# A change to a kernel

A Trainium2 kernel in raw Bass. Each change is traced through the code before it is run; then its result is given, and at the end why.

## The inputs

From the reference program:

~~~python
D_MODEL = 2048
BATCH = 1
SEQ = 256
DEPTH = 1
HEAD_DIM = 128
NSA_HEADS = 8
NSA_KV_HEADS = 2
CMP_LEN = 32
CMP_STRIDE = 16
CMP_HIDDEN = 2 * HEAD_DIM
SEL_BLOCK = 64
SEL_TOP_N = 16
NSA_WINDOW = 512
NSA_Q_CHUNK = 64
SWA_HEADS = 8
SWA_KV_HEADS = 2
SWA_WINDOW = 128
MOBA_HEADS = 8
MOBA_KV_HEADS = 2
MOBA_BLOCK = 256
MOBA_TOP_K = 3
MOBA_Q_CHUNK = 16
BAND_BLOCK = 128
N_BUCKETS = 32
BUCKET_MAX_DIST = 128
TOTAL_HEADS = NSA_HEADS + SWA_HEADS + MOBA_HEADS
N_BRANCHES = 3
MIX_WIDTH = NSA_HEADS * HEAD_DIM
D_FF = 4 * D_MODEL
RMS_EPS = 1e-6
NEG_INF = -1e30
FORCE_SCORE = 1e30
TINY = 1e-30
SPLIT_POINTS = tuple(int(v) for v in np.cumsum(SPLIT_SIZES)[:-1])
D_IN = sum(SPLIT_SIZES)
DEPTH_2 = 2
CHUNK = 64
Q_BLOCK = 128
NORM_EPS = 1e-6
A_HEADS = 8
A_HEAD_DIM = 128
IDX_HEADS = 16
IDX_DIM = 64
TOPK_MAX = 256
POOL_WINDOWS = (2, 4, 8, 16)
POOL_GROUP = 256
POOL_WIDTH = POOL_GROUP * len(POOL_WINDOWS)
C_HEADS = 8
Q_LORA = 512
KV_LORA = 256
QK_NOPE = 128
QK_ROPE = 64
def setup_inputs(seed=0):
    out = dict(first_inputs(seed))
    for name, value in second_inputs(seed + 1).items():
        if name != "x":
            out[name + "_2"] = value
    return out
def setup_inputs(seed=0):
    import zlib
    import numpy as np
    out = dict(_drawn_inputs(seed))
    spreads = {}
    factors = {'swa_sinks': 4.01,
     'norm_mix': 3.519,
     'q_norm_g_2': 8.0,
     'kv_norm_g_2': 4.335,
     'lru_ba_2': 200.0,
     'lru_bx_2': 153.408,
     'lru_conv_b_2': 64.0,
     'lru_wa_2': 35.768,
     'lru_lambda_2': 26.432,
     'lru_conv_w_2': 8.0,
     'lru_wx_2': 8.0}
    for name, (base, spread) in spreads.items():
        noise = np.random.default_rng([zlib.crc32(name.encode()), seed]).standard_normal(out[name].shape)
        drawn = base * np.exp(spread * noise) if base else spread * noise
        out[name] = jnp.asarray(drawn.astype(out[name].dtype))
    for name, factor in factors.items():
        out[name] = (out[name] * factor).astype(out[name].dtype)
    return out
~~~

## The kernel

This version passes the check below. Parts that the changes do not touch are left out, as marked.

~~~python
from contextlib import ExitStack
import numpy as np
import concourse.bass as bass
from concourse import mybir
F32 = mybir.dt.float32
F32R = mybir.dt.float32r
I32 = mybir.dt.int32
ALU = mybir.AluOpType
ACT = mybir.ActivationFunctionType
AX = mybir.AxisListType.X
P = 128
TOK = 256
# ... lines 13 to 18 left out
RING = 8
SPLIT = 4
CHUNK = 1024
A_TAIL = 268
AB_TAIL = 368
BW = 512
NCH = 8
# ... lines 26 to 54 left out
def shape_tables():
# ... lines 56 to 70 left out
    k1, k0 = np.arange(256)[None, :], np.arange(128)[None, :]
    ok = np.concatenate([k1 < ((P + i) // 64 + 1) * 64, k0 < (i // 64 + 1) * 64], 1)
# ... lines 73 to 85 left out
def build_program(nc, d):
    with ExitStack() as ctx:
        def sb(name, shape, dt=F32):
            return ctx.enter_context(nc.sbuf_tensor(name, shape, dt))
        def sem(name):
            return ctx.enter_context(nc.semaphore(name))
        xres = sb("xres", [P, 2, D])
        rows_guard = [nc.sbuf_tensor("l_rows", [P, 2, KT * TOK], F32), nc.sbuf_tensor("m_rows", [P, 2, KT * TOK], F32)]
        l_rows, m_rows = [g.__enter__() for g in rows_guard]
        for g in reversed(rows_guard):
# ... lines 96 to 104 stand in the diff
        cx_guard = [nc.sbuf_tensor("cx_hi", [P, 8, TOK], F32R), nc.sbuf_tensor("cx_lo", [P, 8, TOK], F32R)]
        cx = tuple(g.__enter__() for g in cx_guard)
        for g in reversed(cx_guard):
            g.__exit__(None, None, None)
        late = sb("late", [P, 4096])
        main = sb("main", [P, 11136])
        ps = ctx.enter_context(nc.psum_tensor("ps", [P, 8, 512], F32))
# ... lines 112 to 120 left out
        raw_in = [sem(f"raw_in{i}") for i in range(RING)]
        hi_done, lo_done, chunk_used = sem("hi_done"), sem("lo_done"), sem("chunk_used")
# ... lines 123 to 142 left out
        ST = {n: st[:, 2 * i:2 * i + 2] for i, n in enumerate(
# ... lines 144 to 167 left out
        cst = sb("cst", [P, 48 + 16 + 32 + 240 + 30 + 256 + 8])
# ... lines 169 to 189 left out
        hg = view(late, 2264, 2, 2, 30)
        rel4 = late[:, 2384:2416]
        hgr = main[0:30, T0:T0 + 512]
        cwin = [main[:, T0 + 480 * j:T0 + 480 * (j + 1)] for j in range(4)]
        ch = tuple(m[:, 0:8, :].rearrange("p a b -> p (a b)")[:, 0:1920].rearrange("p (s l c) -> p s l c", s=2, l=32) for m in mh)
        def wait(eng, s, v):
            if not isinstance(v, int) or v > 0:
# ... lines 197 to 232 stand in the diff
                    xl = lhs[1][:, kt, tt * P:(tt + 1) * P]
                    o = out[:, tt, :]
                    nc.tensor.matmul(o, xh, hi[:, j, :], start=first and j == 0, stop=False)
                    nc.tensor.matmul(o, xh, lo[:, j, :], start=False, stop=False)
                    m = nc.tensor.matmul(o, xl, hi[:, j, :], start=False, stop=last and j == len(kts) - 1)
            m.then_inc(chunk_used, 1)
        def mm_block(pe, q, u, par, lhs, k0=0, nch=NCH, kt0=0, w=BW, hook=None, need=None, turns=None,
                     hook_at=1, each=None, turn_at=1):
            if turns is not None:
                turns(0)
            wait(pe, acc_free, u - 1)
            for c in range(nch):
                if turns is not None:
# ... lines 246 to 251 left out
                elif need is not None and c % 2 == 0:
                    pe.wait_ge(need[0], need[1] + c // 2 + 1)
                mm_chunk(pe, q, k0 + c, lhs, (kt0 + 2 * c, kt0 + 2 * c + 1), acc(par, w), c == 0, c == nch - 1, w)
                if c == hook_at and hook is not None:
                    hook()
                if each is not None:
                    each(c)
        def turn(pe, t, rows, ready, n=4):
            pe.wait_ge(*ready)
            wait(pe, lhs_ready, t)
# ... lines 262 to 265 left out
        def turn_hi(act, t, dst, gain=None, n=4):
            act.wait_ge(tp_done, t + 1)
            if gain is None:
                i = nc.scalar.activation(dst[0], tp4, ACT.Copy)
            else:
                for j in range(n):
                    i = nc.scalar.activation(dst[0][:, j, :], tp4[:, j, :], ACT.Copy, scale=gain[:, j:j + 1])
# ... lines 273 to 275 left out
        def turn_lo(dve, t, dst, gain=None, n=4):
            if gain is None or n < 4:
                dve.wait_ge(thi_done, t + 1)
            if gain is None:
# ... lines 280 to 306 left out
        def units_a():
            us = []
            for h in range(HEADS):
# ... lines 310 to 312 left out
                for b, (kc, vcol) in enumerate(((1536, 1792), (2048, 2304))):
# ... lines 314 to 329 left out
        def pe_attend(pe, us, n0, e0, g0, T, between=None):
            for i in range(len(us) + 4):
                if i < len(us) and (us[i].new_q or us[i].new_k):
                    u, e = us[i], e0 + turned_by(us, i) - 1
                    wait(pe, at_qk, e + 1 - len(T["bt"]))
                    src = [(j, a) for j, a in enumerate(u.q) if u.new_q] + [(2 + j, a) for j, a in enumerate(u.k) if u.new_k]
# ... lines 336 to 339 left out
                if 0 <= j < len(us):
# ... lines 341 to 343 left out
                    wait(pe, at_l, n + 1 - len(T["bs"]))
                    sc = ps[:, bank(T, "bs", n), :]
                    w1, w0 = u.w
                    for o, tt, w in ((sc[:, 0:w1], 1, w1), (sc[:, w1:w1 + w0], 0, w0)):
                        m = nc.tensor.matmul(o, qs[:, tt * P:(tt + 1) * P], kt[:, 0:w], start=True, stop=u.rope is None)
                        if u.rope is not None:
# ... lines 350 to 352 left out
                if 0 <= j < len(us):
                    u, n = us[j], n0 + j
                    pe.wait_ge(at_p, n + 1)
                    wait(pe, at_ptc, n + 1 - len(T["bp"]))
# ... lines 357 to 364 left out
                if 0 <= j < len(us):
# ... lines 366 to 368 left out
                    if u.first:
                        wait(pe, at_o, g + 1 - len(T["bo"]))
# ... lines 371 to 377 left out
        def act_attend(act, us, n0, e0, g0, T, between=None):
            ends = [j for j, u in enumerate(us) if u.last]
            for i in range(len(us) + out_lag(T)):
# ... lines 381 to 393 left out
                if i < len(us) and (us[i].new_q or us[i].new_k):
# ... lines 395 to 397 left out
                    wait(act, at_s, n0 + (before[-1] if before else 0))
# ... lines 399 to 403 left out
                if 0 <= j < len(us) and us[j].last:
                    u, g = us[j], g0 + ends.index(j)
                    act.wait_ge(at_pv, n0 + j + 1)
                    nc.scalar.activation(u.out[0], ps[:, bank(T, "bo", g), 0:TOK], ACT.Copy).then_inc(at_ohi, 1)
        def dve_attend(dve, us, n0, g0, T, chain, between=None):
            ends = [j for j, u in enumerate(us) if u.last]
            for i in range(len(us) + out_lag(T)):
# ... lines 411 to 426 left out
                if 0 <= j < len(us):
# ... lines 428 to 431 left out
                    wait(dve, at_pt, n - 2)
# ... lines 433 to 437 left out
                    if u.sink is not None:
# ... lines 439 to 441 left out
                if between is not None:
                    between(i)
                j = i - 3
                if 0 <= j < len(us):
                    u, n = us[j], n0 + j
                    dve.wait_ge(at_pt, n + 1)
                    wait(dve, at_pv, n - 1)
# ... lines 449 to 457 left out
        def pool_attend(pool, us, n0, T):
            for j, u in enumerate(us):
# ... lines 460 to 496 left out
        pos_i, pos_f, freq_sb = sb("pos_i", [P, 2], I32), main[:, 10688:10690], main[:, 10690:10722]
# ... lines 498 to 511 left out
        O2, O4, O6 = 2, 4, 6
        UP_CHUNKS = (2, 4, 6, 7, 8, 9, 10)
        Q_AB, Q_ABO, Q_F0, Q_CD, Q_UP, Q_CDO, Q_F1 = 68, 79, 83, 107, 113, 114, 118
# ... lines 515 to 531 left out
        AB_BLOCKS = [(AB_KI + AB_TAIL * j, AB_TAIL) for j in range(3)] + [(AB_QI + BW * j, BW) for j in range(2)]
        AB_BLOCKS += [(BW * j, BW) for j in range(6)]
        AB_POOL = 5
        CD_BLOCKS = ((832, 512), (1344, 512), (1856, 512), (2368, 512), (0, 512), (512, 320))
        CD_LRU = 4
        A_BLOCKS = ((1024, BW), (0, BW), (512, BW), (1536, BW), (2048, A_TAIL), (2048 + A_TAIL, A_TAIL))
        BOTH, LAST = "ASASASASASASASA", "AAASAAASAA"
        A_ORDER = [(b, c) for b in (0, 1) for c in range(NCH)]
        for b, plan in ((2, BOTH), (3, BOTH), (4, LAST)):
# ... lines 541 to 546 stand in the diff
        AMID_A, AMID_B, AMID_C = (4, 1, 32), (36, 1, 48), (4, 2, 24)
        OUT_ORDER = [(b, 1) for b in (1, 2, 3)] + [(0, 1), (0, 0)] + [(b, 0) for b in (1, 2, 3)]
        OUT_PARTS, OUT_ENDS = 12, (20, 24, 28, 32)
        AMID_OUT = (0, 1, OUT_PARTS)
        def amid(plan, i):
            return min(plan[2], plan[0] + plan[1] * (i + 1))
        def split_to(plan, i):
            return amid(plan, i - 1) + SPLIT
        block = ctx.enter_context(nc.Block())
        @block.sync
        def _(sp):
            def load_x(j):
                sp.dma_start(xres[:, :, BW * j:BW * (j + 1)],
                             d["x"][:, BW * j:BW * (j + 1)].rearrange("(t p) n -> p t n", p=P)).then_inc(x_in[j], 16)
            sp.dma_start(ident[:], d["ident"]).then_inc(head_in, 16)
            load_x(0)
            sp.dma_start(pk[:], d["pack"]).then_inc(head_in, 16)
            c, w = A_BLOCKS[0]
            for k in range(NCH):
                load_block(sp, 0, wi, 2 * P * k, c, width=w, nch=1, k0=k)
                if k < 3:
                    load_x(k + 1)
            for k in range(NCH, len(A_ORDER)):
                b, c = A_ORDER[k]
                if b is None:
                    rows = d["cmp_w1"][c // NCH][4 * P * (c % NCH):4 * P * (c % NCH + 1), :]
                    load_chunk(sp, 0, k, rows.rearrange("(k p) n -> p k n", p=P))
                else:
                    col, w = A_BLOCKS[b]
                    load_block(sp, 0, wi, 2 * P * c, col, width=w, nch=1, k0=k)
            for b in range(6):
                load_block(sp, Q_B + b, wi, 0, A_COLS + GATE_COLS + BW * b)
            for m in range(3):
                with sp.Fori(1, 3) as i:
                    q = Q_M + 6 * m - 3 + 3 * i
                    for e in range(2):
                        load_block(sp, q, wi, 0, MERGE0 + D * m + BW * (e - 2) + 2 * BW * i, k0=12 * e)
                        load_block(sp, q, d["w_branch"][m], 0, BW * (e - 2) + 2 * BW * i, nch=4, k0=12 * e + 8)
            for b in range(4):
                load_block(sp, Q_O + b, d["w_out"], 0, BW * b)
            with sp.Fori(0, 4) as g:
                for b in range(4):
                    load_block(sp, Q_MLP + b + 8 * g, d["w_mlp_in"], 0, BW * b + D * g)
                w_down = d["w_mlp_out"][bass.ds(D * g, D), :]
                for b in range(4):
                    load_block(sp, Q_MLP + 4 + b + 8 * g, w_down, 0, BW * b)
            wab = d["ab_w_in"]
            for b, (c, w) in enumerate(AB_BLOCKS):
                o = 0 if b < AB_POOL else O2
                if b == AB_POOL:
                    for x in range(2):
                        load_chunk(sp, Q_AB + b, x, d["pool_w"][BW * x:BW * (x + 1), :].rearrange("(k p) n -> p k n", p=P))
                    load_block(sp, Q_AB + b, wab, 0, c, width=w, k0=o, nch=6)
                    for x in range(2):
                        sp.wait_ge(pool_pe, x + 1)
                        load_block(sp, Q_AB + b, wab, 256 * (6 + x), c, width=w, k0=o + 6 + x, nch=1)
                else:
                    load_block(sp, Q_AB + b, wab, 0, c, width=w, k0=o)
            def load_out(q, o, w):
                for n, (b, h) in enumerate(OUT_ORDER):
                    load_block(sp, q, w, 1024 * h, BW * b, k0=o + 4 * n, nch=4)
            def load_ffn(q, o, layer):
                up, down = d["ffn_up"][layer], d["ffn_down"][layer]
                for g in range(2):
                    with sp.Fori(0, 4) as j:
                        load_block(sp, q + 12 * g + 2 * j, up, 0, D * g + BW * j, k0=o)
                        load_block(sp, q + 12 * g + 1 + 2 * j, up, 0, FF2 + D * g + BW * j, k0=o)
                    for b in range(4):
                        load_block(sp, q + 12 * g + 8 + b, down, D * g, BW * b, k0=o)
            load_out(Q_ABO, O2, d["ab_w_out"])
            load_ffn(Q_F0, O2, 0)
            wcd = d["cd_w_in"]
            for b, (c, w) in enumerate(CD_BLOCKS):
                if b == CD_LRU:
                    for x, name in enumerate(("lru_wa", "lru_wx")):
                        load_chunk(sp, Q_CD + b, O2 + x, d[name].rearrange("(n p) c -> p n c", p=P))
                    load_block(sp, Q_CD + b, wcd, 0, c, width=w, k0=O4, nch=6)
                    for x in range(2):
                        sp.wait_ge(lru_pe, 2 * x + 2)
                        load_block(sp, Q_CD + b, wcd, 256 * (6 + x), c, width=w, k0=O4 + 6 + x, nch=1)
                else:
                    load_block(sp, Q_CD + b, wcd, 0, c, width=w, k0=O2 if b < CD_LRU else O4)
            for c in range(6):
                load_chunk(sp, Q_UP, O4 + c, d["w_q_up"][:, 256 * c:256 * (c + 1)].rearrange("(k p) n -> p k n", p=P))
            for c in range(4):
                load_chunk(sp, Q_UP, O4 + 6 + c, d["w_kv_up"][:, BW * c:BW * (c + 1)].rearrange("(k p) n -> p k n", p=P))
            load_out(Q_CDO, O6, d["cd_w_out"])
            load_ffn(Q_F1, O6, 1)
            for b in range(4):
                sp.wait_ge(out_ready, b + 1)
                sp.dma_start(d["out"][:, BW * b:BW * (b + 1)].rearrange("(t p) n -> p t n", p=P),
                             xres[:, :, BW * b:BW * (b + 1)]).then_inc(out_st, 16)
            sp.wait_ge(out_st, 64)
        @block.gpsimd
        def _(pool):
# ... lines 642 to 671 left out
            pool.sem_inc(merged, 1)
# ... lines 673 to 681 left out
            pool.wait_ge(chunk_used, 8 * Q_O)
# ... lines 683 to 726 left out
        def _(pe):
            pe.wait_ge(head_in, 32)
            def turn_x(j):
                turn(pe, j, xres[:, :, BW * j:BW * (j + 1)], (x_in[j], 16))
            mm_block(pe, 0, 0, 0, lh, need=(lhs_ready, 0), turns=turn_x, turn_at=0)
            def turn_cmp():
                turn(pe, T_CMP, zA[:, :, 1024:1536], (acc_free, 1))
            mm_block(pe, 1, 1, 1, lh, hook=turn_cmp)
            def cmp_chunk(n, k):
                s, c = n // NCH, n % NCH
# ... lines 737 to 744 stand in the diff
                    nc.tensor.matmul(o, ch[0][:, s, l, :], whi[:, j, :], start=l == 0, stop=False)
                    nc.tensor.matmul(o, ch[0][:, s, l, :], wlo[:, j, :], start=False, stop=False)
                    m = nc.tensor.matmul(o, ch[1][:, s, l, :], whi[:, j, :], start=False, stop=l == CMP_LEN - 1)
                m.then_inc(chunk_used, 1)
            for k in range(2 * NCH, A_END[4]):
                b, c = A_ORDER[k]
                if b is None:
                    cmp_chunk(c, k)
                else:
                    if c == 0:
                        pe.wait_ge(acc_free, b - 1)
                    w = A_BLOCKS[b][1]
                    mm_chunk(pe, 0, k, lh, (2 * c, 2 * c + 1), acc(b % 2, w), c == 0, c == NCH - 1, w)
                if (b, c) == (3, NCH - 1):
# ... lines 759 to 782 left out
            mm_block(pe, 7, 5, 1, lh, w=A_BLOCKS[5][1], each=cmp_end)
# ... lines 784 to 807 left out
            for n in (2, 3):
                mm_block(pe, Q_M + 3, U_M + 2 * n, 0, lh, k0=12 * (n - 2))
                mm_block(pe, Q_M + 3, U_M + 2 * n + 1, 1, mh, k0=12 * (n - 2) + 8, nch=4)
            with pe.Fori(0, 2) as i:
                for e in range(2):
                    q, u = Q_M + 6 + 3 * i, U_M + 8 + 2 * e + 4 * i
                    mm_block(pe, q, u, 0, lh, k0=12 * e)
                    mm_block(pe, q, u + 1, 1, mh, k0=12 * e + 8, nch=4, kt0=8)
            for n in range(4):
# ... lines 817 to 821 left out
                mm_block(pe, q, u, 0, lh, k0=12 * (n % 2), hook=hook)
                if n == 0:
                    pe.wait_ge(at_o, G_END)
                mm_block(pe, q, u + 1, 1, cx, k0=12 * (n % 2) + 8, nch=4)
# ... lines 826 to 856 left out
            def pool_product(b):
                pe.wait_ge(pool_dve, 1 + 3 * b)
                pe.wait_ge(raw_in[b], 16 * (Q_AB + AB_POOL + 1))
# ... lines 860 to 862 left out
                for j in range(4):
# ... lines 864 to 868 left out
                    if (b, j) == (0, 0):
                        m.then_inc(chunk_used, 2)
                m.then_inc(pool_pe, 1)
            def index_step(p):
# ... lines 873 to 879 left out
                if p < IDX_HEADS // 2:
                    wait(pe, ix_q, p)
# ... lines 882 to 884 left out
                if p > 0:
                    pe.wait_ge(ix_q, p + 1)
                    for e in range(2):
                        h = 2 * (p - 1) + e
                        wait(pe, ix_r, h - 1)
# ... lines 890 to 893 left out
            for b, (c, w) in enumerate(AB_BLOCKS):
# ... lines 895 to 906 left out
                if b == AB_POOL:
                    pe.wait_ge(lo_done, 8 * (Q_AB + b) + 2)
# ... lines 909 to 933 left out
            def ffn(q, o, u, t, x_t, h):
                for g in range(2):
                    def pair(j, first=False):
# ... lines 937 to 940 left out
                        mm_block(pe, q + 12 * g + 2 * j, u + 12 * g + 2 * j, 0 if u % 2 == 0 else 1, lh, k0=o,
                                 need=(lhs_ready, x_t) if first and g == 0 else None, hook=None if first else before,
                                 turns=new_x(x_t) if first and g == 0 else None)
                        mm_block(pe, q + 12 * g + 2 * j + 1, u + 12 * g + 2 * j + 1, 1 if u % 2 == 0 else 0, lh, k0=o, hook=mine)
# ... lines 945 to 947 left out
                    for b in range(4):
                        def last():
                            turn(pe, t + 8 * g + 7, hid2, (acc_free, u + 12 * g + 8))
                        mm_block(pe, q + 12 * g + 8 + b, u + 12 * g + 8 + b, (u + b) % 2, mh, k0=o,
                                 need=(hid_ready, h + 4 * g) if b == 0 else None, hook=last if b == 0 else None)
            mixer_out(Q_ABO, O2, U_ABO, (pool_dve, 6), ud, N_D, E_D, G_D)
            ffn(Q_F0, O2, U_F0, T_F0, T_ABX, 0)
            def lru_round(n):
                if n == 0:
                    pe.wait_ge(lo_done, 8 * (Q_CD + CD_LRU) + O2 + 2)
# ... lines 958 to 962 left out
                pe.wait_ge(raw_in[O2 + x], 16 * (Q_CD + CD_LRU + 1))
                lw = raw[:, O2 + x, :].rearrange("p (n c) -> p n c", n=LRU_T)
                for j in range(4):
                    t = 4 * (n % 2) + j
                    m = nc.tensor.matmul(pool_out[:, j, :], lw[:, t, :], xc[:, t, :], start=True, stop=True)
                    if (n, j) == (0, 0):
                        m.then_inc(chunk_used, 2)
                m.then_inc(lru_pe, 1)
            for b, (c, w) in enumerate(CD_BLOCKS):
                def each(c, b=b):
                    if (b, c) == (CD_LRU, 0):
# ... lines 974 to 977 left out
                    if b == CD_LRU and c in (3, 4):
# ... lines 979 to 981 left out
                if b == CD_LRU:
                    lru_round(0)
                mm_block(pe, Q_CD + b, U_CD + b, (U_CD + b) % 2, lh, k0=O2 if b < CD_LRU else O4, w=w,
# ... lines 985 to 987 left out
            for c in range(6):
                u = U_UP + c // 2
                pe.wait_ge(acc_free, u - 1)
                mm_chunk(pe, Q_UP, O4 + c, mh, (8, 9, 10, 11), ps[:, 2 * (u % 2):2 * (u % 2) + 2, 256 * (c % 2):256 * (c % 2 + 1)], True, True, 256)
            for c in range(4):
                u = U_UP + 3 + c
                pe.wait_ge(acc_free, u - 1)
                mm_chunk(pe, Q_UP, O4 + 6 + c, mh, (12, 13), acc(u % 2), True, True)
# ... lines 996 to 1003 left out
        def _(act):
            aseq = [0]
            def squares(rows, col, sums):
                for tt in range(2):
                    wait(act, squares_done, aseq[0] - 1)
# ... lines 1009 to 1014 left out
            def scaled(b, u, used, dst, scale, par, w=BW, func=ACT.Copy):
                act.wait_ge(chunk_used, used)
# ... lines 1017 to 1020 left out
            for j in range(4):
                turn_hi(act, j, tiles(lh, 4 * j), gains("norm_mix")[:, 4 * j:4 * j + 4])
                split_hi(act, 0, (2 * j, 2 * j + 1))
                if j == 1:
                    squares(xres[:, :, 0:BW], 0, ssp)
                if j > 0:
                    squares(xres[:, :, BW * j:BW * (j + 1)], j, ssp)
            root(0, ST["root"], ST["mean"])
            act.wait_ge(stat_v, 2)
# ... lines 1030 to 1060 stand in the diff
                nc.scalar.activation(zA[:, tt, A_COLS - n:A_COLS], acc(1, n)[:, tt, :], ACT.Copy, scale=ST["rstd"][:, tt:tt + 1])
            for tt in range(2):
                i = nc.scalar.activation(gsb[:, 1 - tt, :], ps[:, 2 + tt, n:A_TAIL], ACT.Sigmoid, scale=ST["rstd"][:, tt:tt + 1])
            i.then_inc(acc_free, 1)
            def bc_amid(plan, i):
                done, before = amid(plan, i - 1), amid(plan, i - 2)
                if i > 0 and done // 8 > before // 8:
# ... lines 1068 to 1070 left out
                split_hi(act, Q_B, range(SPLIT if i == 0 else split_to(plan, i - 1), split_to(plan, i)))
            act_attend(act, ua, 0, 0, 0, TA, lambda i: bc_amid(AMID_A, i))
            scaled(0, U_C, 8 * Q_C + 8, lambda tt: zC[:, tt, 0:BW], ST["rstd"], 0)
            split_hi(act, Q_B, range(split_to(AMID_A, len(ua) + 3), AMID_B[0] + SPLIT))
# ... lines 1075 to 1078 left out
            def merge_amid(i):
# ... lines 1080 to 1083 left out
                split_hi(act, Q_M, range(SPLIT if i == 0 else split_to(AMID_C, i - 1), split_to(AMID_C, i)))
            act_attend(act, uc, N_C, E_C, G_C, TA, merge_amid)
            split_hi(act, Q_M, (28, 29))
            def gate_unit(q, e, u):
                split_hi(act, q, range(12 * e + 6, 12 * e + 12))
                act.wait_ge(acc_free, u)
                scaled(0, u, 8 * q + 12 * e + 8, lambda tt: sg[:, tt, :], ST["rstd"], 0, func=ACT.Sigmoid)
                split_hi(act, q, range(12 * e + 12, 12 * e + 18))
            for n in (2, 3):
                split_hi(act, Q_M, range(12 * n + 6, 12 * n + 12))
                gate_block(n)
                split_hi(act, Q_M, range(12 * n + 12, 12 * n + 18))
# ... lines 1096 to 1101 left out
            for b in range(4):
                split_hi(act, Q_O + b, range(6, 12))
                act.wait_ge(acc_free, U_O + b + 1)
                squares(xres[:, :, BW * b:BW * (b + 1)], b, ssp)
                split_hi(act, Q_O + b, (12, 13))
# ... lines 1107 to 1109 left out
            def mlp_group(q, u, t, last=False):
                for b in range(4):
                    split_hi(act, q + b, range(6, 12))
                    wait(act, tp_done, t + b)
                    scaled(b, u + b, 8 * (q + b) + 8, lambda tt: hid[:, tt, :], ST["rstd"], b % 2, func=ACT.Relu)
                    split_hi(act, q + b, (12, 13))
                    turn_hi(act, t + b, tiles(mh, 4 * b))
                for b in range(4):
                    split_hi(act, q + 4 + b, range(6, 12))
# ... lines 1119 to 1121 left out
                    split_hi(act, q + 4 + b, (12, 13))
# ... lines 1123 to 1131 left out
            def pool_in(b):
                act.wait_ge(pool_seq, 1)
                act.wait_ge(tp_done, T_PU + b + 1)
                wait(act, pool_pe, b)
                nc.scalar.activation(pu[:, :, PAD:], tp4, ACT.Copy).then_inc(thi_done, 1)
            def pool_hi(b):
                act.wait_ge(pool_dve, 2 + 3 * b)
                nc.scalar.activation(mh[0][:, 8 + 4 * b:12 + 4 * b, :], pb[:, :, PAD:], ACT.Copy).then_inc(pool_act, 1)
            def index_step(p):
                if p == 0:
                    act.wait_ge(ix_t, 1)
                    nc.scalar.activation(kiT, ps[:, 5, 0:TOK], ACT.Copy).then_inc(ix_q, 1)
                if p < IDX_HEADS // 2:
                    act.wait_ge(ix_t, p + 2)
                    wait(act, ix_s, 2 * (p - 1))
                    nc.scalar.activation(TD["qk"][p % 2][:, 0:TOK], ps[:, 4 + p % 2, 0:TOK], ACT.Copy).then_inc(ix_q, 1)
                if p > 0:
                    for e in range(2):
                        h = 2 * (p - 1) + e
                        act.wait_ge(ix_s, h + 1)
                        wait(act, ix_d, h - 1)
                        nc.scalar.activation(relu_h[e], ps[:, 6 + e, 0:384], ACT.Relu).then_inc(ix_r, 1)
            for b, (c, w) in enumerate(AB_BLOCKS):
                o, q = (0 if b < AB_POOL else O2), Q_AB + b
                if b == AB_POOL:
                    pool_in(1)
                    pool_hi(0)
                    split_hi(act, q, (6, 7))
                if b == AB_POOL + 2:
                    index_step(8)
                for x in range(6):
                    if b == AB_POOL + 1:
# ... lines 1164 to 1166 left out
                    split_hi(act, q, (o + 6 + x,))
                scaled(0, 0, 8 * q + o + 8, lambda tt: zab[:, tt, c:c + w], ST["rstd12"], b % 2, w=w)
                if b < 10:
                    for x in range(2):
                        if b == AB_POOL + 1:
                            index_step(6 + x)
                        split_hi(act, q, (o + 12 + x,))
                if b == 3:
                    pool_in(0)
            def mixer_out(q, o, u, us, n, e, g, k, t, gain):
                act_attend(act, us, n, e, g, TD, lambda i: split_hi(
# ... lines 1178 to 1194 left out
            def ffn(q, o, u, t, c0, layer, end):
                act.wait_ge(gain_in, 16 * (4 + 4 * layer))
                for g in range(2):
                    for j in range(4):
                        for val in range(2):
# ... lines 1200 to 1203 left out
                            wait(act, tp_done, tn)
# ... lines 1205 to 1210 left out
                            if not val:
                                wait(act, hid_ready, 8 * layer + 4 * g + j)
# ... lines 1213 to 1218 left out
                            if val:
                                n = (cn + 1) // 2
                                act.wait_ge(conv_ready, n)
                                nc.scalar.activation(mh[0][:, 4 * j:4 * j + 4, :], cg, ACT.Copy).then_inc(hid_hi, 1)
# ... lines 1223 to 1251 left out
            def turned_in(b):
                act.wait_ge(tp_done, T_CD + b + 1)
                if b < 2:
                    nc.scalar.activation(xin[:, 4 * b:4 * b + 4, 3:], tp4, ACT.Copy).then_inc(thi_done, 1)
                else:
                    nc.scalar.activation(gy[:, 4 * b - 8:4 * b - 4, :], tp4, ACT.Gelu_apprx_tanh).then_inc(thi_done, 1)
            for b, (c, w) in enumerate(CD_BLOCKS):
                q, o = Q_CD + b, O2 if b < CD_LRU else O4
                if b == CD_LRU:
                    for x in range(2):
                        lru_gates(x)
                        split_hi(act, q, (o + 4 + x,))
                for x in range(2 if b == 0 else 0, 6):
                    if b == CD_LRU and x == 1:
# ... lines 1266 to 1268 left out
                    if b == CD_LRU and x == 4:
                        lru_exp()
                    if b == CD_LRU + 1 and x == 0:
                        lru_tanh()
                    if b == CD_LRU + 1 and x == 5:
# ... lines 1274 to 1276 left out
                    split_hi(act, q, (o + 6 + x,))
                    if x == 2 and 0 < b < CD_LRU:
# ... lines 1279 to 1284 left out
                if b < 5:
                    split_hi(act, q, (o + 12, o + 13))
# ... lines 1287 to 1295 left out
            for j, n in enumerate(UP_CHUNKS):
                split_hi(act, Q_UP, range(O4 + 4 + (UP_CHUNKS[j - 1] if j else 0), O4 + 4 + n))
                z, c = (zq, BW * j) if j < 3 else (zkv, BW * (j - 3))
                scaled(0, 0, 8 * Q_UP + O4 + n, lambda tt: z[:, tt, c:c + BW], ST["rq"] if j < 3 else ST["rkv"], (U_UP + j) % 2)
            act.wait_ge(lru_v, 3)
            nc.scalar.activation(mh[0][:, 8:16, :], xc, ACT.Copy).then_inc(lru_a, 1)
            act.wait_ge(tp_done, T_QR + 1)
            nc.scalar.activation(krT, tp4[:, 0, :], ACT.Copy).then_inc(thi_done, 1)
            act.wait_ge(tp_done, T_QR + 2)
            nc.scalar.activation(qrT, tp4, ACT.Copy).then_inc(thi_done, 1)
# ... lines 1306 to 1309 left out
        def _(dve):
# ... lines 1311 to 1315 left out
            def mean_square(n, out, sums, width=D):
                dve.wait_ge(squares_done, n)
                chain(nc.vector.tensor_reduce(out, sums, AX, ALU.add))
                nc.vector.tensor_scalar(out, out, 1.0 / width, EPS, ALU.mult, ALU.add).then_inc(stat_v, 1)
# ... lines 1320 to 1344 left out
                    s = slice(N_CMP * (x % 2), N_CMP * (x % 2 + 1))
                    i = nc.vector.tensor_tensor(ch[1][:, x // 2, :, s], cwin[x].rearrange("p (l c) -> p l c", l=CMP_LEN),
                                                ch[0][:, x // 2, :, s].bitcast(F32), ALU.subtract)
                i.then_inc(lhs_ready, 1)
            dve.wait_ge(head_in, 32)
            for j in range(4):
                turn_lo(dve, j, tiles(lh, 4 * j), gains("norm_mix")[:, 4 * j:4 * j + 4])
# ... lines 1352 to 1365 stand in the diff
            chain(nc.vector.tensor_tensor(sp_z, sp_z, sp_e, ALU.mult))
            chain(nc.vector.tensor_tensor(sp_e, sp_z, sp_z, ALU.mult))
            chain(nc.vector.tensor_scalar(sp_t, sp_e, 1.0 / 15, None, ALU.mult))
            for n in (13, 11, 9, 7, 5, 3):
                chain(nc.vector.scalar_tensor_tensor(sp_t, sp_t, 1.0 / n, sp_e, ALU.add, ALU.mult))
# ... lines 1371 to 1383 stand in the diff
            dve.wait_ge(tb_in, BIAS_IN)
            def bc_amid(plan, i):
                split_lo(dve, Q_B, range(SPLIT if i == 0 else split_to(plan, i - 1), split_to(plan, i)))
            dve_attend(dve, ua, 0, 0, TA, chain, lambda i: bc_amid(AMID_A, i))
            split_lo(dve, Q_B, range(split_to(AMID_A, len(ua) + 3), AMID_B[0] + SPLIT))
            dve.wait_ge(tb_in, 2 * BIAS_IN)
# ... lines 1390 to 1392 left out
            def branch_block(n):
                dve.wait_ge(chunk_used, 8 * Q_M + 12 * n + 12)
                dve.wait_ge(acc_free, U_M + 2 * n + 1)
                nc.vector.tensor_tensor(mix[n], mix[n], acc(0 if n < 2 else 1), ALU.mult).then_inc(acc_free, 1)
            def merge_amid(i):
# ... lines 1398 to 1401 left out
                split_lo(dve, Q_M, range(SPLIT if i == 0 else split_to(AMID_C, i - 1), split_to(AMID_C, i)))
            dve_attend(dve, uc, N_C, G_C, TA, chain, merge_amid)
            split_lo(dve, Q_M, (28, 29))
            for n in (2, 3):
                split_lo(dve, Q_M, range(12 * n + 6, 12 * n + 16))
                branch_block(n)
                split_lo(dve, Q_M, (12 * n + 16, 12 * n + 17))
            def branch_unit(q, e, u, dst, merges=None):
                split_lo(dve, q, range(12 * e + 6, 12 * e + 16))
                dve.wait_ge(chunk_used, 8 * q + 12 * e + 12)
                dve.wait_ge(acc_free, u)
                if merges is not None:
                    wait(dve, merged, merges)
                nc.vector.tensor_tensor(dst, sg, acc(1), ALU.mult).then_inc(acc_free, 1)
                split_lo(dve, q, (12 * e + 16, 12 * e + 17))
# ... lines 1417 to 1422 left out
            def add_x(q, u, b):
                dve.wait_ge(chunk_used, 8 * q + 8)
# ... lines 1425 to 1427 left out
            for b in range(4):
                split_lo(dve, Q_O + b, range(6, 12))
                add_x(Q_O + b, U_O + b, b)
                split_lo(dve, Q_O + b, (12, 13))
# ... lines 1432 to 1435 left out
            def mlp_group(q, u, t, last=False):
                for b in range(4):
                    split_lo(dve, q + b, range(6, 12))
                    dve.wait_ge(acc_free, u + b + 1)
                    nc.vector.tensor_tensor(hid, hid, hid, ALU.mult).then_inc(rows_ready, 1)
                    split_lo(dve, q + b, (12, 13))
                    turn_lo(dve, t + b, tiles(mh, 4 * b))
                for b in range(4):
                    split_lo(dve, q + 4 + b, range(6, 12))
                    add_x(q + 4 + b, u + 4 + b, b)
                    split_lo(dve, q + 4 + b, (12, 13))
# ... lines 1447 to 1462 left out
            split_lo(dve, Q_AB, range(6, 14))
# ... lines 1464 to 1483 left out
            def pool_sums(b):
                dve.wait_ge(aux_in, 16)
                dve.wait_ge(thi_done, T_PU + b + 1)
                dve.sem_inc(lhs_ready, 1)
# ... lines 1488 to 1509 left out
            def index_step(p):
                for h in range(max(2 * p - 2, 0), 2 * p):
                    dve.wait_ge(ix_r, h + 1)
                    wait(dve, ix_d, h)
# ... lines 1514 to 1557 left out
            def store_m(used, u, par, b, add):
                dve.wait_ge(chunk_used, used)
# ... lines 1560 to 1586 left out
            def mixer_out(q, o, u, us, n, g, parts):
                def out_amid(i):
                    done = amid(AMID_OUT, i - 1)
                    if i > 0 and done % 4 == 0 and done > amid(AMID_OUT, i - 2):
                        dve.wait_ge(chunk_used, 8 * q + o + done)
# ... lines 1592 to 1596 left out
                for b, end in enumerate(OUT_ENDS):
                    split_lo(dve, q, range(o + at, o + end + SPLIT))
                    at = end + SPLIT
                    dve.wait_ge(chunk_used, 8 * q + o + end)
# ... lines 1601 to 1672 left out
            for b in range(6):
# ... lines 1674 to 1676 left out
                for x in range(2 if b == 0 else 0, 8 if b < 5 else 6):
                    split_lo(dve, q, (o + 6 + x,))
                    if x == 2 and 0 < b < 5:
                        dve.wait_ge(thi_done, T_CD + b)
                        dve.sem_inc(lhs_ready, 1)
# ... lines 1682 to 1722 left out
            k1, k2 = zc[:, :, 768:800], zc[:, :, 800:832]
# ... lines 1724 to 1738 left out
            for n in range(2):
                dve.wait_ge(thi_done, T_QR + n + 1)
                dve.sem_inc(lhs_ready, 1)
# ... lines 1742 to 1791 left out
~~~

## The check

Each version is built for the chip and then run in the instruction-level simulator with its race detector on. The run must end, and the outputs must be finite and agree with the reference within bounds. A version can fail by a data race, a semaphore race, a deadlock, NaN or inf, wrong values, a read of memory that it has not written, or a refusal by the build. The simulator fills memory that was never written with NaN and refuses most reads of bytes that still belong to an earlier tile.

## Change 1, to the kernel above

~~~diff
--- before.py
+++ after.py
@@ -96,9 +96,11 @@
             g.__exit__(None, None, None)
         lh = (sb("l_hi", [P, KT, TOK], F32R), sb("l_lo", [P, KT, TOK], F32R))
         mh = (sb("m_hi", [P, KT, TOK], F32R), sb("m_lo", [P, KT, TOK], F32R))
-        raw = sb("raw", [P, RING, CHUNK])
-        w_hi = sb("w_hi", [P, SPLIT, CHUNK], F32R)
-        w_lo = sb("w_lo", [P, SPLIT, CHUNK], F32R)
+        raw_guard = nc.sbuf_tensor("raw", [P, RING, CHUNK], F32)
+        raw = raw_guard.__enter__()
+        raw_guard.__exit__(None, None, None)
+        w_lo = sb("w_lo", [P, RING, CHUNK], F32R)
+        w_hi = sb("w_hi", [P, RING, CHUNK], F32R)
         ident = sb("ident_sb", [P, P])
         pk = sb("pk_sb", [P, PACK_N])
         st = sb("stats", [P, 128])
@@ -197,36 +199,36 @@
                 eng.wait_ge(s, v)
         def load_chunk(sp, q, k, src):
             n, w = src.shape[1], src.shape[2]
-            wait(sp, lo_done, 8 * q + k - RING + 1)
+            wait(sp, chunk_used, 8 * q + k - RING + 1)
             sp.dma_start(raw[:, k % RING, 0:n * w].rearrange("p (a b) -> p a b", a=n), src).then_inc(raw_in[k % RING], 16)
         def load_block(sp, q, w, row0, col, width=BW, nch=NCH, k0=0, kt=2):
             for c in range(nch):
                 rows = w[row0 + P * kt * c:row0 + P * kt * (c + 1), :]
                 src = rows[:, bass.ds(col, width)]
                 load_chunk(sp, q, k0 + c, src.rearrange("(k p) n -> p k n", p=P))
-        def split_hi(act, q, ks, n=CHUNK):
+        def width(q, k):
+            return WIDTH.get(8 * q + k, CHUNK) if isinstance(q, int) else CHUNK
+        def split_hi(act, q, ks):
             for k in ks:
+                n = width(q, k)
                 wait(act, raw_in[k % RING], 16 * (q + k // RING + 1))
-                wait(act, chunk_used, 8 * q + k - SPLIT + 1)
-                nc.scalar.activation(w_hi[:, k % SPLIT, 0:n], raw[:, k % RING, 0:n], ACT.Copy).then_inc(hi_done, 1)
-        def split_lo(dve, q, ks, n=CHUNK):
+                if n == 0:
+                    act.sem_inc(hi_done, 1)
+                    continue
+                nc.scalar.activation(w_hi[:, k % RING, 0:n], raw[:, k % RING, 0:n], ACT.Copy).then_inc(hi_done, 1)
+        def split_lo(dve, q, ks):
             for k in ks:
+                n = width(q, k)
                 dve.wait_ge(hi_done, 8 * q + k + 1)
-                nc.vector.tensor_tensor(w_lo[:, k % SPLIT, 0:n], raw[:, k % RING, 0:n], w_hi[:, k % SPLIT, 0:n].bitcast(F32),
+                if n == 0:
+                    dve.sem_inc(lo_done, 1)
+                    continue
+                nc.vector.tensor_tensor(w_lo[:, k % RING, 0:n], raw[:, k % RING, 0:n], w_hi[:, k % RING, 0:n].bitcast(F32),
                                         ALU.subtract).then_inc(lo_done, 1)
-        def a_width(k):
-            b, c = A_ORDER[k] if k < len(A_ORDER) else (0, 0)
-            return CHUNK if b is None else 2 * A_BLOCKS[b][1]
-        def split_hi_a(act, k0, k1):
-            for k in range(k0, k1):
-                split_hi(act, 0, (k,), a_width(k))
-        def split_lo_a(dve, k0, k1):
-            for k in range(k0, k1):
-                split_lo(dve, 0, (k,), a_width(k))
         def mm_chunk(pe, q, k, lhs, kts, out, first, last, w=BW):
             pe.wait_ge(lo_done, 8 * q + k + 1)
-            hi = w_hi[:, k % SPLIT, 0:len(kts) * w].rearrange("p (a b) -> p a b", b=w)
-            lo = w_lo[:, k % SPLIT, 0:len(kts) * w].rearrange("p (a b) -> p a b", b=w)
+            hi = w_hi[:, k % RING, 0:len(kts) * w].rearrange("p (a b) -> p a b", b=w)
+            lo = w_lo[:, k % RING, 0:len(kts) * w].rearrange("p (a b) -> p a b", b=w)
             for j, kt in enumerate(kts):
                 for tt in range(2):
                     xh = lhs[0][:, kt, tt * P:(tt + 1) * P]
@@ -541,6 +543,11 @@
             s0 = sum(n is None for n, _ in A_ORDER)
             A_ORDER += [(b, plan[:i].count("A")) if kind == "A" else (None, s0 + plan[:i].count("S")) for i, kind in enumerate(plan)]
         A_ORDER += [(5, c) for c in range(NCH)]
+        WIDTH = {k: 2 * A_BLOCKS[b][1] for k, (b, c) in enumerate(A_ORDER) if b is not None}
+        WIDTH.update({8 * Q_AB + 8 * b + c: 2 * AB_TAIL for b in range(3) for c in range(NCH)})
+        WIDTH.update({8 * (Q_CD + 5) + O4 + c: 2 * CD_BLOCKS[5][1] for c in range(NCH)})
+        WIDTH.update({8 * (Q_AB + AB_POOL) + x: 0 for x in range(2)})
+        WIDTH.update({8 * (Q_CD + CD_LRU) + O2 + x: 0 for x in range(2)})
         A_END = [A_ORDER.index((b, NCH - 1)) + 1 for b in range(6)]
         CMP_END = A_ORDER.index((None, 15)) + 1
         assert len(A_ORDER) == 8 * Q_B
@@ -737,8 +744,8 @@
                 if n == 0:
                     pe.wait_ge(lhs_ready, T_CMP + 1)
                 pe.wait_ge(lo_done, k + 1)
-                whi = w_hi[:, k % SPLIT, :].rearrange("p (a b) -> p a b", a=4)
-                wlo = w_lo[:, k % SPLIT, :].rearrange("p (a b) -> p a b", a=4)
+                whi = w_hi[:, k % RING, :].rearrange("p (a b) -> p a b", a=4)
+                wlo = w_lo[:, k % RING, :].rearrange("p (a b) -> p a b", a=4)
                 o = ps[0:30, 4 + s, 0:256]
                 for j in range(4):
                     l = 4 * c + j
@@ -1030,31 +1037,31 @@
             def rows_a(b):
                 c, w = A_BLOCKS[b]
                 scaled(b, b, A_END[b], lambda tt: zA[:, tt, c:c + w], ST["rstd"], b % 2, w=w)
-            split_hi_a(act, 8, A_END[0] + SPLIT)
+            split_hi(act, 0, range(8, A_END[0] + SPLIT))
             rows_a(0)
-            split_hi_a(act, A_END[0] + SPLIT, A_END[1])
+            split_hi(act, 0, range(A_END[0] + SPLIT, A_END[1]))
             act.wait_ge(cw_ready, 1)
             for x in range(4):
                 i = nc.scalar.activation(ch[0][:, x // 2, :, N_CMP * (x % 2):N_CMP * (x % 2 + 1)],
                                          cwin[x].rearrange("p (l c) -> p l c", l=CMP_LEN), ACT.Copy)
             i.then_inc(thi_done, 1)
-            split_hi_a(act, A_END[1], A_END[1] + SPLIT)
+            split_hi(act, 0, range(A_END[1], A_END[1] + SPLIT))
             rows_a(1)
-            split_hi_a(act, A_END[1] + SPLIT, A_END[1] + SPLIT + 2)
+            split_hi(act, 0, range(A_END[1] + SPLIT, A_END[1] + SPLIT + 2))
             act.wait_ge(sp_v, 1)
             nc.scalar.activation(sp_e, sp_t, ACT.Exp).then_inc(sp_a, 1)
-            split_hi_a(act, A_END[1] + SPLIT + 2, A_END[2] + SPLIT)
+            split_hi(act, 0, range(A_END[1] + SPLIT + 2, A_END[2] + SPLIT))
             rows_a(2)
-            split_hi_a(act, A_END[2] + SPLIT, A_END[3] + SPLIT)
+            split_hi(act, 0, range(A_END[2] + SPLIT, A_END[3] + SPLIT))
             rows_a(3)
-            split_hi_a(act, A_END[3] + SPLIT, A_END[4] + SPLIT)
+            split_hi(act, 0, range(A_END[3] + SPLIT, A_END[4] + SPLIT))
             rows_a(4)
             act.wait_ge(chunk_used, CMP_END)
             nc.scalar.activation(hgr.rearrange("p (s h) -> p s h", s=2), ps[0:30, 4:6, 0:256], ACT.Gelu_apprx_tanh).then_inc(cmp_gelu, 1)
-            split_hi_a(act, A_END[4] + SPLIT, A_END[4] + SPLIT + 2)
+            split_hi(act, 0, range(A_END[4] + SPLIT, A_END[4] + SPLIT + 2))
             act.wait_ge(cmp_pe, 1)
             nc.scalar.activation(hg.rearrange("p a b c -> p (a b c)"), ps[:, 4, 0:120], ACT.Copy).then_inc(cmp_gelu, 1)
-            split_hi_a(act, A_END[4] + SPLIT + 2, A_END[5] + SPLIT)
+            split_hi(act, 0, range(A_END[4] + SPLIT + 2, A_END[5] + SPLIT))
             act.wait_ge(chunk_used, A_END[5])
             n = A_TAIL - GATE_COLS
             for tt in range(2):
@@ -1352,14 +1359,14 @@
                 split_lo(dve, 0, (2 * j, 2 * j + 1))
             mean_square(8, ST["mean"], ssp)
             inverse(0, ST["rstd"], ST["root"])
-            split_lo_a(dve, 8, A_END[0] + SPLIT + 2)
+            split_lo(dve, 0, range(8, A_END[0] + SPLIT + 2))
             dve.wait_ge(small_in, 16 * N_SMALL)
             windows()
-            split_lo_a(dve, A_END[0] + SPLIT + 2, A_END[1])
+            split_lo(dve, 0, range(A_END[0] + SPLIT + 2, A_END[1]))
             windows_lo()
-            split_lo_a(dve, A_END[1], A_END[1] + SPLIT)
+            split_lo(dve, 0, range(A_END[1], A_END[1] + SPLIT))
             softplus_in()
-            split_lo_a(dve, A_END[1] + SPLIT, A_END[2])
+            split_lo(dve, 0, range(A_END[1] + SPLIT, A_END[2]))
             dve.wait_ge(sp_a, 1)
             chain(nc.vector.tensor_scalar(sp_t, sp_e, 2.0, None, ALU.add))
             chain(nc.vector.reciprocal(sp_z, sp_t))
@@ -1371,13 +1378,13 @@
             chain(nc.vector.scalar_tensor_tensor(sp_t, sp_t, 1.0, sp_z, ALU.add, ALU.mult))
             chain(nc.vector.scalar_tensor_tensor(sp_t, sp_t, 2.0, sp_m, ALU.mult, ALU.add))
             nc.vector.tensor_scalar(decay, sp_t, -8.0, None, ALU.mult)
-            split_lo_a(dve, A_END[2], A_END[3] + SPLIT + 2)
+            split_lo(dve, 0, range(A_END[2], A_END[3] + SPLIT + 2))
             bias_rows()
-            split_lo_a(dve, A_END[3] + SPLIT + 2, A_END[5] + 2)
+            split_lo(dve, 0, range(A_END[3] + SPLIT + 2, A_END[5] + 2))
             dve.wait_ge(cmp_pe, 2)
             nc.vector.tensor_copy(kct, ps[:, 5, 0:30])
             nc.vector.tensor_copy(vc[0:N_CMP, :, :], ps[0:N_CMP, 6:8, 0:P]).then_inc(cmp_done, 1)
-            split_lo_a(dve, A_END[5] + 2, A_END[5] + SPLIT)
+            split_lo(dve, 0, range(A_END[5] + 2, A_END[5] + SPLIT))
             dve.wait_ge(acc_free, 6)
             nc.vector.tensor_tensor(gcm, gsb.rearrange("p s (h b) -> p s h b", b=3)[:, :, :, 0],
                                     ccon[:, 30:32].unsqueeze(2).to_broadcast([P, 2, 8]), ALU.mult)
~~~

### Trace

1. The hunks, in the diff's order.
 - Allocation: `raw` is entered and exited at once. `w_lo` and then `w_hi` grow from SPLIT (4) to RING (8) slots.
 - `load_chunk`: the gate moves from `lo_done` to `chunk_used`.
 - `split_hi` loses its `chunk_used` wait. Both splits take a length from `width`. A length of 0 becomes a bare `sem_inc` on `hi_done` or `lo_done`.
 - `mm_chunk` and `cmp_chunk`: slots become `k % RING`.
 - `WIDTH`: 736 for three AB blocks, 640 for CD block 5, A widths from `A_ORDER`, and 0 for two pool and two LRU chunks.
 - The ACT and DVE stages of part A: `split_*_a` become `split_*` with q = 0.

2. Space and aliasing. `raw` is 8·1024·4 = 32768 bytes per partition. Before, it sat beside 16384 + 16384, a total of 65536. Now `w_lo` takes 32768 and `w_hi` 32768, again 65536. `w_lo` is the first allocation after the release and has the size of `raw`, so slot i of one is slot i of the other. `l_rows` and `m_rows` over `lh` and `mh` are allocated in the same enter-then-exit way.

3. Is the in-place subtraction safe? `w_lo[:, k % RING, 0:n] = raw[...] - w_hi[...]` writes each element over its own input. The Trainium skill's VectorE page gives `tensor_tensor` no 2-port mode, so no half-way second stream exists. ACT's read of `raw` ends before `hi_done` reaches k+1, which DVE awaits. The operands are SBUF and 4 bytes wide, legal on both engines.

4. Can a DMA overwrite a slot in use? For global chunk g the wait is `chunk_used >= g-7`.
 - g = 0..7: value at most 0, so no wait, and the slots are fresh.
 - g = 8: waits for 1, so PE has finished chunk 0, which read `w_lo[0]` and `w_hi[0]`.
 - g = 100: waits for 93, so chunk 92 is finished, slot 4 in both.
 ACT's dropped wait is covered: `raw_in` for g follows that DMA, so `w_hi[g % 8]` is free. The removed ACT wait was `g-3`, which is stricter, so the chain closes.

5. Does the shorter lead deadlock? A load of g needs only chunk g-8 consumed. ACT formerly needed g-4 consumed before splitting g, so its order cannot need more now. The loads of pool chunks 8 and 9 keep `pool_pe` 1 and 2. Their `chunk_used` gates are 8q+1 and 8q+2, met by `m.then_inc(chunk_used, 2)` on the first product. LRU chunks 10 and 11 need 8q+3 and 8q+4, met by the same idiom in `lru_round`. No cycle appears in these lines.

6. Widths. A tails load 2·268 = 536, AB tails 2·368 = 736, CD block 5 loads 640, and matmul reads `len(kts) * w`, the same counts. `w_q_up` is 4·256, `w_kv_up` is 2·512, and the LRU tables are 8·128, all 1024. A Fori `q` gives CHUNK; no Fori `q` of the splits meets a narrow chunk. `WIDTH` is assigned before the block bodies call `width`.

7. Raw consumers. `raw[:, O2 + x, :]` is read by PE as weights, and `pool_product` waits on `raw_in[b]`. Under the alias a normal split would destroy these bytes, and width 0 prevents that. Keys are global: q = Q_AB+4 with k = 8, 9 hits 8·(Q_AB+5)+0, 1; q = Q_CD+3 with k = 10, 11 hits 8·(Q_CD+4)+2, 3. Data contents hold.

8. What do the added increments do beside their neighbours? Take ACT in CD block 3, o = 2:
 - x = 1: k = 9, an `activation(...).then_inc(hi_done, 1)`.
 - x = 2: k = 10, `wait(act, raw_in[2], ...)`, then `act.sem_inc(hi_done, 1)`.
 Let G = 8·(Q_CD+4)+2, the global number of k = 10. The activation of G-1 should take `hi_done` from G-1 to G, and the `sem_inc` should take it to G+1. The printed conditionals between these splits concern CD_LRU and CD_LRU+1, or come after the split.

9. Is the `sem_inc` held until the activation has ended? The Trainium skill's PSUM page says semaphore ops run on the sequencer, which waits only for earlier engine instructions to be dispatched; an increment there is not a completion signal. So both increments target `hi_done`, one at the activation's completion and one when the sequencer reaches it.

10. Does the wait between them supply the order? `raw_in[2]` for G comes from a DMA gated by `chunk_used >= G-7`, that is chunk G-8 consumed. It says nothing of the split of G-1. With the ring ahead, G can already be loaded when ACT arrives, so the wait falls through. Nothing printed orders the activation before the `sem_inc`.

11. Follow it to DVE. `split_lo` for G-1 waits `hi_done >= G`. With `hi_done` at G-1, the `sem_inc` can supply G while the activation still writes `w_hi[(G-1) % 8]`. The wait can thus be met by two different increments. The second `sem_inc`, for G+1, can come as early.

12. Is `lo_done` exposed too? In DVE's CD loop, x = 1 issues the subtraction for G-1; x = 2 waits `hi_done >= G+1` and does `dve.sem_inc(lo_done, 1)`. That wait names ACT's progress, not the subtraction's completion. PE's `pe.wait_ge(lo_done, G)` for chunk G-1 can be met early. The AB pool chunks have the same shape on ACT at k = 7, 8, unless the three unprinted lines before that split intervene. DVE's AB loop is left out.

13. Do the older `sem_inc` uses share the defect? `dve.sem_inc(lhs_ready, 1)` follows a wait on `thi_done` for a turn whose PE side itself awaited the earlier `lhs_ready` count. The earlier increments are therefore complete there; the new places have no such link.

14. Weighing. Space, alias, widths, slot reuse and lead all close. What stays open is the bare increment on `hi_done` and `lo_done` beside an engine-attached increment of the same semaphore, with a waiter between the two values. The data conflict it would cause on `w_hi` or `w_lo` is its consequence, so the semaphore race ranks first. The doubt is whether the check places a `sem_inc` after its engine's earlier work; if so, nothing else found would stop this version. The forecast is a semaphore race.

Verdict before the run: it fails with a semaphore race (chance of passing: 42 in 100).

### Result

The version failed with a semaphore race.

~~~text
SemaphoreRace: Activation (I-19092) increments semaphore 108:hi_done from 584 to 585 and is not ordered after DVE (I-23168)'s wait for it >= 578, which can be met by Activation (I-19072) (incremented it to 578) and also by this update: on hardware the wait may pass after either.
~~~

## Trying a fix

Steps 9 to 11 found it. For AB pool chunk 8·73+0 the bare Activation increment takes `hi_done` from 584 to 585, unordered after the increment to 578 that DVE's wait counts. Each bare increment must await its predecessors' completion; `lo_done`, step 12, needs the same.

~~~diff
--- before.py
+++ after.py
@@ -214,4 +214,5 @@
                 wait(act, raw_in[k % RING], 16 * (q + k // RING + 1))
                 if n == 0:
+                    act.wait_ge(hi_done, 8 * q + k)
                     act.sem_inc(hi_done, 1)
                     continue
@@ -222,4 +223,5 @@
                 dve.wait_ge(hi_done, 8 * q + k + 1)
                 if n == 0:
+                    dve.wait_ge(lo_done, 8 * q + k)
                     dve.sem_inc(lo_done, 1)
                     continue
~~~

Each bare increment now follows a wait for the 8q+k increments before it, so it comes after every increment that an earlier wait counts. The awaited count comes only from earlier work of the same engine, so no cycle arises, and all totals stay. The two LRU chunks are covered by the same lines. The remaining risk is a later fault that the first one hid, in the aliased `raw` and `w_lo` slots or in left-out lines; that seems smaller. Chance of passing: 83 in 100.

The patched version passed the check.

The pass confirms that the two waits order the bare increments in the check; the patched version was not run on a chip. The patch cures the fault. It keeps the eight-slot ring, the alias and the zero widths, and gives up only the sequencers' freedom to pass these increments while earlier splits run. The `lo_done` wait was not tested alone, so its need is argued, not proven. No other printed place needs it.

## Why change 1 failed

The deciding rule is on the Trainium skill's PSUM page: a sequencer-only increment follows the dispatch of earlier engine work, not its completion. Before the change these chunks had real activations and subtractions, which incremented on completion in each engine's strict FIFO.

By that rule a chip would be harmed too: DVE could read unfinished `w_hi` and, through the alias, overwrite `raw` while ACT reads it (not run).

The trace in hindsight. The forecast was right. Steps 8 to 11 decided it: an attached and a bare increment share `hi_done`, and the `raw_in` wait reaches back only to chunk G-8. The trace followed the CD chunks; the reported pair is the AB one, which step 12 mentions with a caveat for left-out lines.

Step 3 is false in "ACT's read of `raw` ends before `hi_done` reaches k+1": a bare increment can supply that count first, as step 11 itself implies. Step 4's "so the chain closes" and step 14's "Space, alias, widths, slot reuse and lead all close" are then false for the alias and slot reuse too: with `lo_done` early, PE could count a chunk used before its subtraction has ended.

The result settles step 14's doubt whether the check places a `sem_inc` after its engine's earlier work: it does not. Step 12's `lo_done` fault was never reported; the patched version orders it as well.

To carry over. When an engine instruction's completion increment is replaced by a bare `sem_inc` on the same semaphore, check, for every wait for a lower count, that the `sem_inc` is ordered after that wait or after the increments that it counts, since dispatch of the earlier instructions is not their completion. A wait for the previous count, as in the patch, is one way to get this order and not the only one.
